# A change to a kernel

A Trainium2 kernel in raw Bass. Each change is traced through the code before it is run; then its result is given, and at the end why.

## The inputs

From the reference program:

~~~python
D_MODEL = 1024
BATCH = 1
SEQ = 256
DEPTH = 1
N_META = 16
EPS = 1e-6
SB_HEADS = 8
SB_HEAD_DIM = D_MODEL // 16
SB_WIDTH = SB_HEADS * SB_HEAD_DIM
SB_BLOCK = 128
GLA_HEADS = 4
GLA_DV = D_MODEL // 8
GLA_DK = GLA_DV // 2
GLA_WIDTH = GLA_HEADS * GLA_DV
GLA_KW = GLA_HEADS * GLA_DK
GLA_GATE_RANK = 16
GLA_TAU = 16.0
GLA_CHUNK = 64
MIX_WIDTH = SB_WIDTH + GLA_WIDTH
IN_SPLITS = [SB_WIDTH, SB_WIDTH, SB_WIDTH, GLA_KW, GLA_KW, GLA_WIDTH, GLA_WIDTH, GLA_GATE_RANK]
IN_COLS = sum(IN_SPLITS)
PEER_HEADS = 8
PEER_NKEYS = 128
PEER_TOPK = 16
PEER_QDIM = 128
PEER_HALF = PEER_QDIM // 2
N_EXPERTS = PEER_NKEYS * PEER_NKEYS
PEER_BLOCK = 256
N_HEADS = 8
HEAD_DIM = 128
ATTN_WIDTH = N_HEADS * HEAD_DIM
N_IDX_HEADS = 8
IDX_DIM = 64
TOPK_MAX = 256
CONV_WIDTH = D_MODEL
CONV_K = 3
D_FF = ((8 * D_MODEL // 3 + 255) // 256) * 256
Q_BLOCK = 128
IDX_SCALE = (N_IDX_HEADS ** -0.5) * (IDX_DIM ** -0.5)
PROJ_WIDTH = int(sum(_PROJ_SIZES))
_drawn_inputs = setup_inputs
def setup_inputs(seed=0):
    out = dict(first_inputs(seed))
    for name, value in second_inputs(seed + 1).items():
        if name != "x":
            out[name + "_2"] = value
    return out
def setup_inputs(seed=0):
    import zlib
    import numpy as np
    out = dict(_drawn_inputs(seed))
    spreads = {}
    factors = {'norm_ffn_g_2': 4.068, 'norm_final_g_2': 2.824}
    for name, (base, spread) in spreads.items():
        noise = np.random.default_rng([zlib.crc32(name.encode()), seed]).standard_normal(out[name].shape)
        drawn = base * np.exp(spread * noise) if base else spread * noise
        out[name] = __import__('jax').numpy.asarray(drawn.astype(out[name].dtype))
    for name, factor in factors.items():
        out[name] = (out[name] * factor).astype(out[name].dtype)
    return out
~~~

## The kernel

This version passes the check below. Parts that the changes do not touch are left out, as marked.

~~~python
import math
from contextlib import ExitStack
import numpy as np
import concourse.bass as bass
from concourse import mybir
F32 = mybir.dt.float32
F32R = mybir.dt.float32r
BF16 = mybir.dt.bfloat16
U32 = mybir.dt.uint32
ALU = mybir.AluOpType
ACT = mybir.ActivationFunctionType
AX = mybir.AxisListType
P = 128
D = 1024
C = D // P
META = 16
REAL = 256
T = META + REAL
EPS = 1e-6
SB_HEADS, SB_DIM = 8, 64
GLA_HEADS, GLA_DK, GLA_DV = 4, 64, 128
GLA_RANK, GLA_TAU = 16, 16.0
SUB = 16
SUBS = REAL // SUB
KEY_BUFS = 4
CLAMP = 40.0
PH, NKEYS, TOPK = 8, 128, 16
CHAINS = 2 * PH
SLOTS = CHAINS * TOPK
ROW = 2 * D
ROWS = 8
DIAGS = 4
SPREAD = TOPK + 8 * (TOPK - 1)
HEADS, HEAD_DIM = 8, 128
IDX_HEADS, IDX_DIM = 8, 64
# ... lines 36 to 38 left out
D_FF = ((8 * D // 3 + 255) // 256) * 256
# ... lines 40 to 42 left out
COLS = 128
# ... lines 44 to 46 left out
def stages():
# ... lines 48 to 51 left out
    first, at = {}, 0
    for name, n in counts:
        first[name] = at
        at += n
    return first, dict(counts), at
# ... lines 57 to 64 stand in the diff
SMALL_COLS = _at
KEYS_COLS = PH * NKEYS
KIWI_COLS = C * (2 * IDX_DIM + IDX_HEADS)
TILE0 = {}
_at = 0
for _name, _n in (("w_in_features", 16), ("w_in_values", 12), ("w_out", 8), ("w_peer_q", 8),
                  ("w_in_2_features", 44), ("w_in_2_values", 12),
                  ("w_in_2_gates", 16), ("w_conv_out_2", 8), ("w_attn_out_2", 8), ("w_out_2", 8), ("w_gate_up_2", 2 * FF)):
# ... lines 73 to 79 stand in the diff
        def sem(name):
            return ctx.enter_context(nc.semaphore(name))
        ps = ctx.enter_context(nc.psum_tensor("ps", [P, 8, 512], F32))
        work = sb("work", [P, NKEYS * REAL])
        ring = sb("ring", [P, RING, BLOCK])
        res = sb("res", [P, C, T])
        w_hi = sb("w_hi", [P, RING, BLOCK], F32R)
        w_lo = sb("w_lo", [P, RING, BLOCK], F32R)
        x_hi = sb("x_hi", [P, C * T], F32R)
        x_lo = sb("x_lo", [P, C * T], F32R)
        small = sb("small", [P, SMALL_COLS])
        ones = sb("ones", [P, P])
        eps = sb("eps", [P, 1])
# ... lines 93 to 98 stand in the diff
            return x[:, 0:C * n].rearrange("p (c t) -> p c t", c=C)
        x_parts = {n: (tokens_of(x_hi, n), tokens_of(x_lo, n)) for n in (T, REAL)}
        def view(name):
# ... lines 102 to 108 stand in the diff
            at, parts = 0, {}
            for name, n in sizes:
                parts[name] = work[:, at:at + n]
                if offsets is not None:
# ... lines 113 to 147 left out
        base = ROWS * ROW
        route = {}
        for name, n in (("qp", PH * REAL), ("sc", CHAINS * 2 * NKEYS), ("v", 2 * TOPK), ("cand", SPREAD),
                        ("tv", SLOTS), ("gate", SLOTS), ("sum", CHAINS), ("rsum", CHAINS), ("ix", 2 * TOPK),
# ... lines 152 to 161 stand in the diff
        expert = route["expert"].bitcast(U32)
        two = carve([("feat2", 60 * T), ("v2", 3 * D), ("kidup", T), ("wi", 16), ("score", 2 * T),
                     ("rel", 2 * T), ("selb", 2 * T), ("top8", 16), ("vis", 144), ("lm", 2 * T), ("pr", 2 * T),
                     ("stat", 4 * 16), ("pT", 2 * W), ("ya", C * REAL), ("yc", C * REAL),
# ... lines 166 to 175 left out
        ya = two["ya"].rearrange("p (c t) -> p c t", c=C)
# ... lines 177 to 182 left out
        outT = ffa["outT"].rearrange("p (c t) -> p c t", c=C)
        sq_late = work[:, NKEYS * REAL - C * T:]
        landed = [sem(f"landed{i}") for i in range(RING)]
        block_begun, w_hi_ready, w_lo_ready = sem("block_begun"), sem("w_hi_ready"), sem("w_lo_ready")
        x_hi_ready, x_lo_ready = sem("x_hi_ready"), sem("x_lo_ready")
        keys_landed, kiwi_landed = sem("keys_landed"), sem("kiwi_landed")
# ... lines 189 to 191 left out
        vec_step, act_step, pool_step = sem("vec_step"), sem("act_step"), sem("pool_step")
        tile_ready = sem("tile_ready")
        tile_taken = [sem(f"tile_taken{i}") for i in range(BANKS)]
        squares_ready, folded, sum_ready, root_ready, normed = (
# ... lines 196 to 199 left out
        kbd_ready, z0_ready, z_ready, z_taken, soft_ready, sp_ready, s_ready, d_ready, a_ready = (
            sem(n) for n in ("kbd_ready", "z0_ready", "z_ready", "z_taken", "soft_ready", "sp_ready",
                             "s_ready", "d_ready", "a_ready"))
        vbd_ready, sb_out_ready, sb_mixed, pe_used_sp = (
            sem(n) for n in ("vbd_ready", "sb_out_ready", "sb_mixed", "pe_used_sp"))
        z0_taken, qbd_zeroed = sem("z0_taken"), sem("qbd_zeroed")
        head_sq, head_sum, head_logged, head_rooted = (
            sem(n) for n in ("head_sq", "head_sum", "head_logged", "head_rooted"))
        q_exp_in, q_exp, q_decayed, k_exp, k_decayed, k_used = (
            sem(n) for n in ("q_exp_in", "q_exp", "q_decayed", "k_exp", "k_decayed", "k_used"))
        gla_masked, gla_meta_taken, gla_out_ready, silu_ready, gla_mixed = (
            sem(n) for n in ("gla_masked", "gla_meta_taken", "gla_out_ready", "silu_ready", "gla_mixed"))
        residual, meta_values_ready = sem("residual"), sem("meta_values_ready")
        key_scores_ready, key_scores_taken, tops_shifted, tops_exp, experts_chosen, gates_ready = (
            sem(n) for n in ("key_scores_ready", "key_scores_taken", "tops_shifted", "tops_exp",
                             "experts_chosen", "gates_ready"))
# ... lines 216 to 223 stand in the diff
            sem(n) for n in ("logits_ready", "masked_ready", "probs_ready", "probs_scaled",
                             "probs_turned", "turned_taken"))
        attn_ready, attn_taken, conv_ready, sigmoid_ready, conv_gated, mixed_ready = (
            sem(n) for n in ("attn_ready", "attn_taken", "conv_ready", "sigmoid_ready", "conv_gated",
                             "mixed_ready"))
        vis_ready = sem("vis_ready")
        X_MIX = 3
        X_CONV, X_ATTN, X_MIXED, X_FFN = X_MIX + 1, X_MIX + 2, X_MIX + 3, X_MIX + 4
        HIDDEN0 = 2 * (X_FFN + 1)
        def split_hi(act, b, turn=None):
# ... lines 234 to 239 left out
            nc.scalar.activation(w_hi[:, k, :], ring[:, k, :], ACT.Copy).then_inc(w_hi_ready, 1)
# ... lines 241 to 247 left out
        def operand_hi(act, n, src, ready, value, each=1, halves=(0, 1)):
            tokens = src.shape[2]
            for half in halves:
                if ready is not None:
                    act.wait_ge(ready, value + each * half)
                c = slice(4 * half, 4 * half + 4)
                nc.scalar.activation(x_parts[tokens][0][:, c, :], src[:, c, :], ACT.Copy).then_inc(x_hi_ready, 1)
        def operand_lo(dve, n, src, halves=(0, 1)):
            tokens = src.shape[2]
            for half in halves:
                dve.wait_ge(x_hi_ready, 2 * n + half + 1)
                c = slice(4 * half, 4 * half + 4)
                nc.vector.tensor_tensor(x_parts[tokens][1][:, c, :], src[:, c, :],
                                        x_parts[tokens][0][:, c, :].bitcast(F32),
                                        ALU.subtract).then_inc(x_lo_ready, 1)
# ... lines 263 to 268 left out
            eng.wait_ge(tile_taken[g % BANKS], g // BANKS + 1)
        def tiles_are_taken(eng, g):
# ... lines 271 to 277 stand in the diff
        @block.sync
        def _(sp):
            for piece in range(4):
                sp.dma_start(res[:, 2 * piece:2 * piece + 2, :].rearrange("p c t -> p (c t)"),
                             x_dram[:, 2 * T * piece:2 * T * (piece + 1)]).then_inc(x_landed[piece], 16)
            sp.dma_start(small[:, :], small_dram).then_inc(small_landed, 16)
# ... lines 284 to 289 stand in the diff
                    sp.dma_start(ring[:, k, :], stream[i * RING + k]).then_inc(landed[k], 16)
            for b in range(BLOCKS // RING * RING, BLOCKS):
# ... lines 292 to 298 stand in the diff
        @block.gpsimd
        def _(pool):
            g = nc.gpsimd
            for tile, value in ((ones[:, :], 1.0), (eps[:, :], EPS), (one["ones_t"], 1.0), (zeros[:, :], 0.0), (ident[:, :], 0.0),
# ... lines 303 to 334 left out
            for n in range(SLOTS):
                if n % TOPK == 0:
                    pool.wait_ge(experts_chosen, n // TOPK + 1)
                if n >= ROWS:
                    pool.wait_ge(row_used, n - ROWS + 1)
                g.indirect_dma_start(
# ... lines 341 to 347 stand in the diff
                            pattern=[[-1, META + P]], channel_multiplier=1).then_inc(vis_ready, 1)
            pool.wait_ge(sigmoid_ready, 1)
            for n in range(C):
                tile_is_taken(pool, TILE0["w_conv_out_2"] + n)
                g.tensor_tensor(yco[:, n, :], yco[:, n, :], feat2[:, GB + n, META:],
                                ALU.mult).then_inc(conv_gated, 1)
# ... lines 354 to 356 left out
        def _(pe):
            mm = nc.tensor.matmul
            def norm(k, tokens):
                pe.wait_ge(folded, k + 1)
                mm(ps[:, norm_bank(k), 0:tokens], ones[:, 0:P], var[:, 0:tokens], start=True,
                   stop=True).then_inc(sum_ready, 1)
            def parts_ready(b, turn=0):
                pe.wait_ge(w_lo_ready, turn * RING + (b + 1))
            def column_block(b, g, tokens, turn=0, tile_turn=None, owed=False, operand=None):
# ... lines 366 to 371 left out
                for n, (c, part) in enumerate(products):
# ... lines 373 to 376 left out
                    last = mm(out, w[:, k, c * P:(c + 1) * P], x[:, c, :], start=n == 0, stop=n == 3 * C - 1)
# ... lines 378 to 380 left out
            def columns(name, tokens, operand, owed=False):
                b0, g0, n = FIRST[name], TILE0[name], COUNT[name]
# ... lines 383 to 521 left out
            for j in range(2):
                last = mm(ps[:, 4 + j, :], ones[:, 0:P], one["sqh"][:, 512 * j:512 * j + 512],
# ... lines 524 to 530 left out
            def turn_tokens(t, bank):
                for c in range(C):
                    last = nc.tensor.transpose(ps[:, bank + c // 4, P * (c % 4):P * (c % 4) + P],
                                               xn2[:, c, P * t:P * t + P], ident[:, :])
                last.then_inc(x_turned, 1)
            def key_scores(h):
# ... lines 537 to 539 left out
                for half in range(2):
                    rows = slice(64 * half, 64 * half + 64)
                    for t in range(2):
                        at = REAL * (h % 2) + P * t
                        last = mm(ps[:, 4 + half, at:at + P], qp[rows, h, t * P:t * P + P],
                                  keys_w[rows, h, :], start=True, stop=True)
                last.then_inc(key_scores_ready, 1)
            pe.wait_ge(normed, 4)
            turn_tokens(0, 6)
            b0, g0 = FIRST["w_peer_q"], TILE0["w_peer_q"]
# ... lines 550 to 553 left out
                else:
                    key_scores(h - 1)
            key_scores(PH - 1)
# ... lines 557 to 582 stand in the diff
            xh4, xl4 = x_hi[:, 0:RING * REAL], x_lo[:, 0:RING * REAL]
            def row_block(b, turn=0, n=0):
                parts_ready(b, turn)
                pe.wait_ge(x_lo_ready, turn * RING + (n + 1))
                k = b % RING
                xh, xl = xh4[:, k * REAL:(k + 1) * REAL], xl4[:, k * REAL:(k + 1) * REAL]
                for n, (w, x) in enumerate([(w_hi, xh), (w_hi, xl), (w_lo, xh)]):
                    for m in range(C):
                        i = mm(ps[:, 4 + m // 2, 256 * (m % 2):256 * (m % 2) + 256], w[:, k, m * P:(m + 1) * P],
                               x, start=False, stop=True, skip_group_check=True)
                        if n == m == 0:
                            i.then_inc(block_begun, 1)
# ... lines 595 to 607 stand in the diff
                for c in range(C):
                    last = mm(ps[:, 5, 8 * t:8 * t + 8], xn[:, c, META + P * t:META + P * t + P],
                              kiwi_w[:, c, P:P + IDX_HEADS], start=c == 0, stop=c == C - 1)
            last.then_inc(kiwi_ready, 1)
            for n in range(16):
# ... lines 613 to 621 left out
                rows = slice(64 * (h % 2), 64 * (h % 2) + 64)
# ... lines 623 to 635 left out
            def attention_turn(n):
# ... lines 637 to 643 left out
                for c in range(t + 1):
                    last = nc.tensor.transpose(turned[:, P * (c + 1):P * (c + 2)],
                                               p[:, META + P * c:META + P * (c + 1)], ident[:, :])
                last.then_inc(probs_turned, 1)
            def attention_values(n):
# ... lines 649 to 653 left out
                cols = slice(P * h, P * h + P)
                mm(o, v2[0:META, 0, cols], pT[0:META, n % 2, 0:P], start=True, stop=False)
                for c in range(t + 1):
                    last = mm(o, v2[:, 1 + c, cols], pT[:, n % 2, P * (c + 1):P * (c + 2)], start=False,
                              stop=c == t)
                last.then_inc(attn_ready, 1)
            b0, g0 = FIRST["w_in_2_gates"], TILE0["w_in_2_gates"]
# ... lines 661 to 675 left out
                    attention_scores(n + 1)
            for n in range(2, 8):
# ... lines 678 to 684 stand in the diff
            with pe.Fori(0, turns) as i:
                for k in range(RING):
                    row_block(b0 + k, i, HIDDEN0 + k)
# ... lines 688 to 694 stand in the diff
            steps = [0]
            def link(ins):
                steps[0] += 1
                ins.then_inc(act_step, 1)
                act.wait_ge(act_step, steps[0])
            def square(src, sq, piece):
                c = slice(2 * piece, 2 * piece + 2)
                a(sq[:, c, :], src[:, c, :], ACT.Square).then_inc(squares_ready, 1)
# ... lines 703 to 709 stand in the diff
                act.wait_ge(tile_ready, turn + g + 1)
                a(out, bank_of(g)[0:rows, 0:tokens], ACT.Copy).then_inc(tile_taken[g % BANKS], 1)
            def ahead(b, turn=None):
                split_hi(act, b + LEAD, turn)
# ... lines 714 to 719 left out
            for piece in range(4):
                act.wait_ge(x_landed[piece], 16)
# ... lines 722 to 819 left out
            def top_exp(c):
                act.wait_ge(tops_shifted, c + 1)
                g = route["gate"][:, TOPK * c:TOPK * c + TOPK]
                a(g, g, ACT.Exp, accum_out=route["sum"][:, c:c + 1]).then_inc(tops_exp, 1)
            def coefficient(n):
                act.wait_ge(dotted, n + 1)
# ... lines 826 to 828 left out
                link(a(route["coef"][:, n:n + 1], route["gelu"][:, n:n + 1], ACT.Copy,
                       scale=route["gate"][:, n:n + 1]))
                if n >= DIAGS:
# ... lines 832 to 844 stand in the diff
            nc.scalar.preload_act_table_set("gelu_and_others")
            for n in range(SLOTS):
                c, s = n // TOPK, n % TOPK
                coefficient(n)
# ... lines 849 to 874 stand in the diff
            a(two["kidup"], ps[:, 4, 0:T], ACT.Copy).then_inc(kiwi_taken, 1)
            a(two["wi"], ps[:, 5, 0:16], ACT.Copy, scale=IDX_SCALE).then_inc(kiwi_taken, 1)
# ... lines 877 to 886 left out
            def probs(n):
# ... lines 888 to 891 left out
                a(pr[:, n % 2, 0:seen], lm[:, n % 2, 0:seen], ACT.Exp, bias=stat[:, 16 + n:17 + n],
                  accum_out=stat[:, 32 + n:33 + n]).then_inc(probs_ready, 1)
# ... lines 894 to 932 left out
            act.wait_ge(tile_ready, TILE0["w_out_2"])
            operand_hi(act, X_MIXED, ya, mixed_ready, 1)
            for n in range(8):
                ahead(FIRST["w_out_2"] + n)
                if n % 2:
# ... lines 938 to 945 stand in the diff
                for k in range(RING):
                    ahead(b0 + k, t)
                    if k < 2:
                        g = g0 + k
# ... lines 950 to 956 left out
            def row_operand(src, b, turn=None):
                ahead(b, turn)
                k = b % RING
                a(x_hi[:, k * REAL:(k + 1) * REAL], src, ACT.Copy).then_inc(x_hi_ready, 1)
            tiles_are_taken(act, g0 + 2 * FF)
            b0 = FIRST["w_down_2"]
            with act.Fori(0, FF // RING) as i:
                for k in range(RING):
                    row_operand(hidden[:, i * RING + k, :], b0 + k, i)
            for n in range(FF // RING * RING, FF):
                row_operand(hidden[:, n, :], b0 + n)
# ... lines 968 to 974 stand in the diff
            steps = [0]
            def link(ins):
                steps[0] += 1
                ins.then_inc(vec_step, 1)
# ... lines 979 to 985 stand in the diff
                if piece == 3:
# ... lines 987 to 993 stand in the diff
                        fold(k, sq, piece)
                for half in range(2):
                    c = slice(4 * half, 4 * half + 4)
                    link(tt(dst[:, c, :], src[:, c, :], small[:, at + 4 * half:at + 4 * half + 4].unsqueeze(2)
                            .broadcast_to([P, 4, n]), ALU.mult))
                dve.wait_ge(root_ready, k + 1)
                for half in range(2):
                    c = slice(4 * half, 4 * half + 4)
                    tt(dst[:, c, :], dst[:, c, :], rstd[:, 0:n].unsqueeze(1).broadcast_to([P, 4, n]),
                       ALU.mult).then_inc(normed, 1)
            def take(g, out, tokens, turn=0, rows=P):
                dve.wait_ge(tile_ready, turn + g + 1)
                v.tensor_copy(out, bank_of(g)[0:rows, 0:tokens]).then_inc(tile_taken[g % BANKS], 1)
            def ahead(b, turn=None):
                split_lo(dve, b + LEAD, turn)
# ... lines 1009 to 1130 left out
            def add_tiles(name, norm_id, sq):
                for n in range(8):
                    ahead(FIRST[name] + n)
                    g = TILE0[name] + n
                    dve.wait_ge(tile_ready, g + 1)
                    tt(res[:, n, META:], res[:, n, META:], bank_of(g)[:, 0:REAL], ALU.add).then_inc(
                        tile_taken[g % BANKS], 1)
                    if n % 2 == 0 and n:
                        fold(norm_id, sq, n // 2 - 1)
                fold(norm_id, sq, 3)
# ... lines 1141 to 1151 left out
            def settled():
                dve.wait_ge(vec_step, steps[0])
            def mark(ins):
                steps[0] += 1
                ins.then_inc(vec_step, 1)
# ... lines 1157 to 1225 left out
            def dot(n):
# ... lines 1227 to 1230 left out
                if n >= 2:
                    dve.wait_ge(dotted, n - 1)
                bank = (6, 0)[t]
                v.tensor_tensor_reduce(
                    R["product"][:, D * (n % 2):D * (n % 2) + D], gathered[:, n % ROWS, 0:D],
                    ps[:, bank:bank + 2, :].rearrange("p b n -> p (b n)"), 1.0, 0.0, ALU.mult, ALU.add,
                    R["dot"][:, n:n + 1]).then_inc(dotted, 1)
# ... lines 1238 to 1241 left out
                        route_step(0, step)
            for step in range(STEPS):
                route_step(1, step)
# ... lines 1245 to 1259 stand in the diff
                if c + 2 < CHAINS:
                    for step in ((0, 1), (2, 3))[s] if s < 2 else (s + 2,):
# ... lines 1262 to 1285 stand in the diff
            for t in range(2):
                seen = META + P * (t + 1)
                for h in range(IDX_HEADS):
# ... lines 1289 to 1293 left out
                    ts(out, ps[:, 4 + n % 2, 0:seen], 0.0, two["wi"][:, n:n + 1], ALU.max,
                       ALU.mult).then_inc(idx_taken, 1)
# ... lines 1296 to 1315 left out
            at = SMALL["conv"][0]
# ... lines 1317 to 1361 left out
            for n in range(8):
# ... lines 1363 to 1367 left out
                dve.wait_ge(tile_taken[g % BANKS], g // BANKS + 1)
                dve.wait_ge(conv_gated, n + 1)
                i = tt(ya[:, n, :], yc[:, n, :], yco[:, n, :], ALU.add)
# ... lines 1371 to 1378 stand in the diff
                for k in range(RING):
                    ahead(b0 + k, i)
                    if k > 1:
                        g = g0 + k
                        dve.wait_ge(tile_taken[(g - 2) % BANKS], i + ((g - 2) // BANKS + 1))
                        dve.wait_ge(tile_ready, i * RING + (g + 1))
                        tt(hidden[:, i * 2 + (k - 2), :], bank_of(g)[:, 0:REAL], sg[:, k - 2, :],
                           ALU.mult).then_inc(tile_taken[g % BANKS], 1)
            def row_operand(src, n, b, turn=None):
                k, t = b % RING, 0 if turn is None else turn
                dve.wait_ge(x_hi_ready, t * RING + (n + 1))
                part = slice(k * REAL, (k + 1) * REAL)
                tt(x_lo[:, part], src, x_hi[:, part].bitcast(F32), ALU.subtract).then_inc(x_lo_ready, 1)
                ahead(b, turn)
            b0 = FIRST["w_down_2"]
            with dve.Fori(0, FF // RING) as i:
                for k in range(RING):
# ... lines 1396 to 1404 stand in the diff
def rows_to_blocks(w):
    return w.reshape(-1, P, BLOCK)
def kernel(**inputs):
# ... lines 1408 to 1410 left out
    w1, w2 = a["w_in"][0], a["w_in_2"][0]
    o1 = np.cumsum([0, 512, 512, 512, 256, 256, 512, 512, 16])
    o2 = np.cumsum([0, 1024, 1024, 1024, 512, 64, 8, 1024, 1024, 1024, 1024, 1024])
    def cut(w, o, *ids):
        return np.concatenate([w[:, o[i]:o[i + 1]] for i in ids], axis=1)
    gate = a["w_gate_2"][0].reshape(D, FF // 2, 1, 2 * COLS)
    up = a["w_up_2"][0].reshape(D, FF // 2, 1, 2 * COLS)
    gate_up = np.concatenate([gate, up], axis=2).reshape(D, 2 * D_FF)
    stream = np.concatenate([
# ... lines 1420 to 1432 left out
    assert stream.shape == (BLOCKS, P, BLOCK)
    def features(w):
        return w.reshape(C, P, -1).transpose(1, 0, 2).reshape(P, -1)
# ... lines 1436 to 1445 stand in the diff
        "conv": a["conv_w_2"][0].reshape(CONV_K * C, P).T,
    }
    small = np.concatenate([parts[k].reshape(P, n) for k, (_, n) in SMALL.items()], axis=1)
    tokens = np.concatenate([a["meta_tokens"], a["x"][0]])
# ... lines 1450 to 1461 stand in the diff
~~~

## The check

Each version is built for the chip and then run in the instruction-level simulator with its race detector on. The run must end, and the outputs must be finite and agree with the reference within bounds. A version can fail by a data race, a semaphore race, a deadlock, NaN or inf, wrong values, a read of memory that it has not written, or a refusal by the build. The simulator fills memory that was never written with NaN and refuses most reads of bytes that still belong to an earlier tile.

## Change 1, to the kernel above

~~~diff
--- before.py
+++ after.py
@@ -57,8 +57,8 @@
 FIRST, COUNT, BLOCKS = stages()
 SMALL = {}
 _at = 0
-for _name, _n in (("glr", C * GLA_RANK), ("meta_2", C * META), ("gate_up", GLA_HEADS * GLA_DK), ("norm1", C), ("norm2", C),
-                  ("norm_f", C), ("norm_mix", C), ("norm_ffn", C), ("norm_final", C), ("sb_norm", 4),
+for _name, _n in (("glr", C * GLA_RANK), ("gate_up", GLA_HEADS * GLA_DK), ("norm1", C), ("norm2", C),
+                  ("norm_ffn", C), ("norm_final", C), ("sb_norm", 4),
                   ("gla_norm", 4), ("b_gate", 2), ("conv", CONV_K * C)):
     SMALL[_name] = (_at, _n)
     _at += _n
@@ -73,7 +73,7 @@
     TILE0[_name] = _at
     _at += _n
 BANKS = 4
-def build(nc, stream, rows_dram, small_dram, keys_dram, kiwi_dram, x_dram, out_dram):
+def build(nc, stream, rows_dram, small_dram, keys_dram, kiwi_dram, x_dram, gain_rows_dram, meta_2_dram, out_dram):
     with ExitStack() as ctx:
         def sb(name, shape, dt=F32):
             return ctx.enter_context(nc.sbuf_tensor(name, shape, dt))
@@ -93,6 +93,9 @@
         zeros = sb("zeros", [P, P])
         ident = sb("ident", [P, P])
         iota = sb("iota", [P, NKEYS])
+        gain_rows = sb("gain_rows", [P, 2 * D])
+        gain_f, gain_mix = gain_rows[:, 0:D], gain_rows[:, D:2 * D]
+        meta_tok = sb("meta_tok", [META, D])
         spare = sb("spare", [P, 2 * T])
         var, rstd = spare[:, 0:T], spare[:, T:2 * T]
         def tokens_of(x, n):
@@ -102,7 +105,6 @@
             at, n = SMALL[name]
             return small[:, at:at + n]
         glr_w = view("glr").rearrange("p (c n) -> p c n", c=C)
-        meta_2 = view("meta_2").rearrange("p (c t) -> p c t", c=C)
         gate_up_w = view("gate_up")
         one_at = {}
         def carve(sizes, offsets=None):
@@ -152,10 +154,10 @@
                         ("pos", TOPK), ("hi", TOPK), ("lo", TOPK), ("af", TOPK), ("bf", TOPK), ("row1", TOPK),
                         ("eq1", TOPK * TOPK), ("eq2", TOPK * TOPK), ("i1", TOPK), ("i2", TOPK),
                         ("expert", SLOTS), ("dot", SLOTS), ("gelu", SLOTS), ("coef", SLOTS),
-                        ("diag", DIAGS * P), ("product", 2 * D), ("ytok", D)):
+                        ("diag", DIAGS * P), ("product", 2 * D), ("scaled", D), ("normed", D), ("stats", 24)):
             route[name] = work[:, base:base + n]
             base += n
-        assert base <= one_at["keys"], base
+        assert base <= one_at["sq"], base
         qp = route["qp"].rearrange("p (h t) -> p h t", h=PH)
         sc = route["sc"].rearrange("p (c n) -> p c n", c=CHAINS)
         diag = route["diag"].rearrange("p (d n) -> p d n", d=DIAGS)
@@ -216,8 +218,11 @@
         row_landed = [sem(f"row_landed{i}") for i in range(ROWS)]
         row_used, dotted, diag_ready, x_turned = (
             sem(n) for n in ("row_used", "dotted", "diag_ready", "x_turned"))
-        y_summed, y_taken, y_turned, y_ready = (
-            sem(n) for n in ("y_summed", "y_taken", "y_turned", "y_ready"))
+        gains_landed = sem("gains_landed")
+        tok_scaled, tok_rooted, tok_kept, tok_normed, tok_turned, kept_turned, tok_squared = (
+            sem(n) for n in ("tok_scaled", "tok_rooted", "tok_kept", "tok_normed", "tok_turned", "kept_turned", "tok_squared"))
+        early_hi, early_lo, xn_copied = sem("early_hi"), sem("early_lo"), sem("xn_copied")
+        y_ready = sem("y_ready")
         kiwi_ready, kiwi_taken, idx_ready, idx_taken = (
             sem(n) for n in ("kiwi_ready", "kiwi_taken", "idx_ready", "idx_taken"))
         logits_ready, masked_ready, probs_ready, probs_scaled, probs_turned, turned_taken = (
@@ -271,7 +276,7 @@
             for bank in range(BANKS):
                 eng.wait_ge(tile_taken[bank], (g - bank + BANKS - 1) // BANKS)
         def norm_bank(k):
-            return 2 if k in (2, 5) else 7
+            return 2 if k == 3 else 7
         def bank_of(g):
             return ps[:, g % BANKS, :]
         block = ctx.enter_context(nc.Block())
@@ -284,6 +289,8 @@
             for b in range(RING):
                 sp.dma_start(ring[:, b, :], stream[b]).then_inc(landed[b], 16)
             sp.dma_start(one["keys"], keys_dram).then_inc(keys_landed, 16)
+            sp.dma_start(gain_rows[:, :], gain_rows_dram).then_inc(gains_landed, 16)
+            sp.dma_start(meta_tok[:, :], meta_2_dram).then_inc(gains_landed, 16)
             with sp.Fori(1, BLOCKS // RING) as i:
                 for k in range(RING):
                     sp.wait_ge(w_lo_ready, i * RING + (k + 1 - RING))
@@ -292,7 +299,7 @@
                 sp.wait_ge(w_lo_ready, b + 1 - RING)
                 sp.dma_start(ring[:, b % RING, :], stream[b]).then_inc(landed[b % RING], 16)
             for half in range(2):
-                sp.wait_ge(normed, 2 * 5 + half + 1)
+                sp.wait_ge(normed, 2 * 3 + half + 1)
                 part = slice(half * 4 * REAL, (half + 1) * 4 * REAL)
                 sp.dma_start(out_dram[:, part], outT.rearrange("p c t -> p (c t)")[:, part]).then_inc(stored, 16)
             sp.wait_ge(stored, 32)
@@ -341,7 +348,7 @@
                     out=gathered[:, n % ROWS, :], out_offset=None, in_=rows_dram,
                     in_offset=bass.IndirectOffsetOnAxis(ap=expert[:, n:n + 1], axis=0)
                 ).then_inc(row_landed[n % ROWS], 16)
-            pool.wait_ge(y_ready, 1)
+            pool.wait_ge(dotted, SLOTS)
             g.memset(two["vis"], 0.0).then_inc(pool_step, 1)
             pool.wait_ge(pool_step, 4)
             g.affine_select(out=two["vis"], in_=two["vis"], compare_op=ALU.is_ge, fill=NEG, base=META,
@@ -557,26 +564,52 @@
             tiles_are_taken(pe, g0 + PH)
             turn_tokens(1, 0)
             X_BANK, Y_BANK = (6, 0), (4, 2)
+            def open_rows(t):
+                for c in range(C):
+                    mm(ps[:, Y_BANK[t] + c // 4, P * (c % 4):P * (c % 4) + P],
+                       res[:, c, META + P * t:META + P * t + P], ident[:, :], start=c % 4 == 0, stop=False,
+                       skip_group_check=True)
             def add_row(n):
                 t, k = n // (SLOTS // 2), n % (SLOTS // 2)
                 pe.wait_ge(diag_ready, n + 1)
                 for j in range(2):
                     last = mm(ps[:, Y_BANK[t] + j, :], diag[:, n % DIAGS, :],
                               gathered[:, n % ROWS, D + 512 * j:D + 512 * j + 512],
-                              start=k == 0, stop=k == SLOTS // 2 - 1)
+                              start=False, stop=k == SLOTS // 2 - 1, skip_group_check=True)
                 last.then_inc(row_used, 1)
-            def turn_sums(t, done):
-                pe.wait_ge(y_taken, 2 * t + 2)
+            def turn_normed(half, at):
+                pe.wait_ge(tok_normed, at)
+                for c in range(4 * half, 4 * half + 4):
+                    last = nc.tensor.transpose(ps[:, 6 + half, P * (c % 4):P * (c % 4) + P],
+                                               route["normed"][:, P * c:P * c + P], ident[:, :])
+                last.then_inc(tok_turned, 1)
+            def turn_meta():
+                pe.wait_ge(tok_normed, 3)
+                pe.wait_ge(xn_copied, 2)
+                pe.wait_ge(early_lo, 2)
                 for c in range(C):
-                    last = nc.tensor.transpose(ps[:, X_BANK[t] + c // 4, P * (c % 4):P * (c % 4) + P],
-                                               route["ytok"][:, P * c:P * c + P], ident[:, :])
-                last.then_inc(done, 1)
+                    last = nc.tensor.transpose(ps[:, 6, META * c:META * c + META],
+                                               route["normed"][0:META, P * c:P * c + P], ident[0:META, 0:META])
+                last.then_inc(tok_turned, 1)
+            def turn_kept(t):
+                pe.wait_ge(tok_kept, t + 1)
+                for c in range(C):
+                    last = nc.tensor.transpose(ps[:, 4 + c // 4, P * (c % 4):P * (c % 4) + P],
+                                               route["scaled"][:, P * c:P * c + P], ident[:, :])
+                last.then_inc(kept_turned, 1)
             pe.wait_ge(key_scores_taken, PH)
+            open_rows(0)
             for n in range(SLOTS):
+                if n == SLOTS // 2:
+                    open_rows(1)
                 add_row(n)
-                if n == SLOTS // 2 + 4:
-                    turn_sums(0, y_turned)
-            turn_sums(1, y_ready)
+                if n == SLOTS // 2 + 18:
+                    turn_normed(0, 1)
+                    turn_normed(1, 2)
+                elif n == SLOTS // 2 + 20:
+                    turn_kept(0)
+                elif n == SLOTS // 2 + 26:
+                    turn_meta()
             def open_sums():
                 for n in range(4):
                     mm(ps[:, 4 + n, :], zeros[:, :], res[:, 0:2, 0:REAL], start=True, stop=True)
@@ -595,13 +628,19 @@
             def close_sums():
                 mm(ps[:, 7, 0:1], zeros[:, :], ones[:, 0:1], start=False, stop=True,
                    skip_group_check=True).then_inc(y_ready, 1)
-            norm(2, REAL)
-            norm(3, T)
+            pe.wait_ge(early_hi, 3)
+            pe.wait_ge(early_lo, 3)
+            for half in range(2):
+                turn_normed(half, 4 + half)
             b0, g0 = FIRST["w_in_2_features"], TILE0["w_in_2_features"]
             for n in range(4):
                 column_block(b0 + n, g0 + n, T, operand=X_MIX if n == 0 else None)
+                if n == 0:
+                    turn_kept(1)
             xn = tokens_of(sq_late, T)
             pe.wait_ge(kiwi_landed, 16)
+            pe.wait_ge(xn_copied, 5)
+            pe.wait_ge(residual, 4)
             for c in range(C):
                 mm(ps[:, 4, 0:T], kiwi_w[:, c, 0:P], xn[:, c, :], start=c == 0, stop=c == C - 1)
             for t in range(2):
@@ -678,7 +717,7 @@
                 column_block(FIRST["w_conv_out_2"] + n, TILE0["w_conv_out_2"] + n, REAL)
             columns("w_attn_out_2", REAL, X_ATTN)
             columns("w_out_2", REAL, X_MIXED)
-            norm(4, REAL)
+            norm(2, REAL)
             columns("w_gate_up_2", REAL, X_FFN)
             open_sums()
             b0, turns = FIRST["w_down_2"], FF // RING
@@ -688,7 +727,7 @@
             for k in range(turns * RING, FF):
                 row_block(b0 + k, 0, HIDDEN0 + k)
             close_sums()
-            norm(5, REAL)
+            norm(3, REAL)
         @block.scalar
         def _(act):
             a = nc.scalar.activation
@@ -703,7 +742,7 @@
             def root(k):
                 nc.scalar.preload_act_table_set("natural_log_exp_and_others")
                 act.wait_ge(sum_ready, k + 1)
-                n = T if k in (0, 3) else REAL
+                n = T if k == 0 else REAL
                 link(a(rstd[:, 0:n], ps[:, norm_bank(k), 0:n], ACT.Ln, scale=1.0 / D, bias=eps[:, 0:1]))
                 a(rstd[:, 0:n], rstd[:, 0:n], ACT.Exp, scale=-0.5).then_inc(root_ready, 1)
             def take(g, out, tokens, turn=0, rows=P):
@@ -832,13 +871,41 @@
                     act.wait_ge(row_used, n - DIAGS + 1)
                 a(diag[:, n % DIAGS, :], ident[:, :], ACT.Copy,
                   scale=route["coef"][:, n:n + 1]).then_inc(diag_ready, 1)
-            def take_sums(t):
-                act.wait_ge(row_used, SLOTS // 2 * (t + 1))
-                if t:
-                    act.wait_ge(y_turned, 1)
-                for j in range(2):
-                    a(route["ytok"][:, 512 * j:512 * j + 512], ps[:, (4, 2)[t] + j, :],
-                      ACT.Copy).then_inc(y_taken, 1)
+            stats = route["stats"].rearrange("p (t k) -> p t k", t=3)
+            def token_squares(t):
+                act.wait_ge(tok_scaled, t + 1)
+                link(a(route["qp"][:, 0:D].rearrange("p (b n) -> p b n", b=2), ps[:, (4, 2)[t]:(4, 2)[t] + 2, :],
+                       ACT.Square, scale=D ** -0.5, accum_out=stats[:, t, 0:1]))
+            def first_root(t):
+                link(a(stats[:, t, 2:3], stats[:, t, 0:1], ACT.Ln, bias=eps[:, 0:1]))
+                link(a(stats[:, t, 3:4], stats[:, t, 2:3], ACT.Exp, scale=-1.0))
+                link(a(stats[:, t, 4:5], stats[:, t, 2:3], ACT.Copy, scale=-0.5))
+            def second_root(t):
+                act.wait_ge(tok_squared, t + 1)
+                link(a(stats[:, t, 5:6], stats[:, t, 1:2], ACT.Ln, scale=stats[:, t, 3:4], bias=eps[:, 0:1]))
+                a(stats[:, t, 6:7], stats[:, t, 5:6], ACT.Exp, scale=-0.5,
+                  bias=stats[:, t, 4:5]).then_inc(tok_rooted, 1)
+                a(stats[:, t, 7:8], stats[:, t, 2:3], ACT.Exp, scale=-0.5).then_inc(tok_rooted, 1)
+            def meta_root():
+                act.wait_ge(gains_landed, 32)
+                link(a(route["qp"][0:META, D:2 * D], meta_tok[:, :], ACT.Square, scale=D ** -0.5,
+                       accum_out=stats[0:META, 2, 0:1]))
+                link(a(stats[0:META, 2, 2:3], stats[0:META, 2, 0:1], ACT.Ln, bias=eps[0:META, 0:1]))
+                a(stats[0:META, 2, 6:7], stats[0:META, 2, 2:3], ACT.Exp, scale=-0.5).then_inc(tok_rooted, 1)
+            xn_late = tokens_of(sq_late, T)
+            def turned_part(half, tokens):
+                n = tokens.stop - tokens.start
+                if n == META:
+                    return ps[:, 6, 0:C * META].rearrange("p (c t) -> p c t", c=C), slice(0, C)
+                return ps[:, 6 + half, :].rearrange("p (c t) -> p c t", c=4), slice(4 * half, 4 * half + 4)
+            def part_hi(at, half, tokens, signal):
+                src, c = turned_part(half, tokens)
+                act.wait_ge(tok_turned, at)
+                a(x_parts[T][0][:, c, tokens], src, ACT.Copy).then_inc(signal, 1)
+            def part_copy(half, tokens, signal, at):
+                act.wait_ge(signal, at)
+                src, c = turned_part(half, tokens)
+                a(xn_late[:, c, tokens], src, ACT.Copy).then_inc(xn_copied, 1)
             act.wait_ge(consts, CONSTS)
             for c in range(2):
                 top_exp(c)
@@ -849,26 +916,40 @@
                 if s == 12 and c + 2 < CHAINS:
                     nc.scalar.preload_act_table_set("natural_log_exp_and_others")
                     top_exp(c + 2)
+                    if n == SLOTS // 2 + 12:
+                        meta_root()
+                        first_root(0)
+                        second_root(0)
                     nc.scalar.preload_act_table_set("gelu_and_others")
                 if n == SLOTS // 2 + 3:
-                    take_sums(0)
-            take_sums(1)
+                    token_squares(0)
+                elif n == SLOTS // 2 + 20:
+                    for half in range(2):
+                        part_hi(1 + half, half, slice(META, META + P), early_hi)
+                elif n == SLOTS // 2 + 23:
+                    for half in range(2):
+                        part_copy(half, slice(META, META + P), early_lo, half + 1)
+                elif n == SLOTS // 2 + 28:
+                    part_hi(3, 0, slice(0, META), early_hi)
+                elif n == SLOTS // 2 + 31:
+                    part_copy(0, slice(0, META), early_lo, 3)
+            nc.scalar.preload_act_table_set("natural_log_exp_and_others")
+            token_squares(1)
+            first_root(1)
+            second_root(1)
+            act.dma_start(two["ya"][:, 0:KIWI_COLS], kiwi_dram).then_inc(kiwi_landed, 16)
+            for half in range(2):
+                part_hi(4 + half, half, slice(META + P, T), x_hi_ready)
+            b0, g0 = FIRST["w_in_2_features"], TILE0["w_in_2_features"]
+            ahead(b0)
+            for half in range(2):
+                part_copy(half, slice(META + P, T), x_lo_ready, 2 * X_MIX + half + 1)
+            ahead(b0 + 1)
             sq = tokens_of(sq_late, T)
             sq_r = tokens_of(sq_late, REAL)
-            act.wait_ge(y_ready, 1)
-            act.dma_start(two["ya"][:, 0:KIWI_COLS], kiwi_dram).then_inc(kiwi_landed, 16)
-            for piece in range(4):
-                act.wait_ge(residual, piece + 1)
-                square(res[:, :, META:], sq_r, piece)
-            root(2)
-            for piece in range(4):
-                act.wait_ge(normed, 2 * 2 + piece // 2 + 1)
-                square(res, sq, piece)
-            root(3)
-            operand_hi(act, X_MIX, sq, normed, 2 * 3 + 1)
-            b0, g0 = FIRST["w_in_2_features"], TILE0["w_in_2_features"]
             for n in range(4):
-                ahead(b0 + n)
+                if n > 1:
+                    ahead(b0 + n)
                 take(g0 + n, feat2[:, n, :], T)
             ahead(b0 + 4)
             act.wait_ge(kiwi_ready, 1)
@@ -938,8 +1019,8 @@
                     tile_is_taken(act, TILE0["w_out_2"] + n - 1)
                     tile_is_taken(act, TILE0["w_out_2"] + n)
                     square(res[:, :, META:], sq_r, n // 2)
-            root(4)
-            operand_hi(act, X_FFN, tokens_of(sq_late, REAL), normed, 2 * 4 + 1)
+            root(2)
+            operand_hi(act, X_FFN, tokens_of(sq_late, REAL), normed, 2 * 2 + 1)
             b0, g0 = FIRST["w_gate_up_2"], TILE0["w_gate_up_2"]
             def gate_tiles(turn=None):
                 t = 0 if turn is None else turn
@@ -968,7 +1049,7 @@
             for piece in range(4):
                 act.wait_ge(residual, 4 + piece + 1)
                 square(res[:, :, META:], sq_r, piece)
-            root(5)
+            root(3)
         @block.vector
         def _(dve):
             v = nc.vector
@@ -979,7 +1060,7 @@
                 dve.wait_ge(vec_step, steps[0])
             tt, ts, stt = v.tensor_tensor, v.tensor_scalar, v.scalar_tensor_tensor
             def fold(k, sq, piece):
-                n = T if k in (0, 3) else REAL
+                n = T if k == 0 else REAL
                 dve.wait_ge(squares_ready, 4 * k + piece + 1)
                 if piece:
                     link(tt(sq[:, 0:2, :], sq[:, 0:2, :], sq[:, 2 * piece:2 * piece + 2, :], ALU.add))
@@ -987,7 +1068,7 @@
                     tt(var[:, 0:n], sq[:, 0, :], sq[:, 1, :], ALU.add).then_inc(folded, 1)
                     dve.wait_ge(folded, k + 1)
             def norm(k, src, gain, dst, sq=None):
-                n = T if k in (0, 3) else REAL
+                n = T if k == 0 else REAL
                 at = SMALL[gain][0]
                 for piece in range(4):
                     if sq is not None:
@@ -1245,15 +1326,44 @@
             for c in range(2):
                 gates(c, 0)
                 gates(c, 1)
-            def add_turned(t, bank, signal):
-                for m in range(4):
-                    r = res[:, 2 * m:2 * m + 2, META + P * t:META + P * t + P]
-                    i = tt(r, r, ps[:, bank + m // 2, 256 * (m % 2):256 * (m % 2) + 256].rearrange(
-                        "p (c t) -> p c t", c=2), ALU.add)
-                    if signal is None:
-                        mark(i)
-                    else:
-                        i.then_inc(signal, 1)
+            stats = route["stats"].rearrange("p (t k) -> p t k", t=3)
+            xn_late = tokens_of(sq_late, T)
+            def scale_sums(t):
+                dve.wait_ge(row_used, SLOTS // 2 * (t + 1))
+                dve.wait_ge(gains_landed, 32)
+                tt(R["scaled"], ps[:, (4, 2)[t]:(4, 2)[t] + 2, :].rearrange("p b n -> p (b n)"), gain_f,
+                   ALU.mult).then_inc(tok_scaled, 1)
+            def square_scaled(t):
+                dve.wait_ge(tok_scaled, t + 1)
+                v.tensor_tensor_reduce(R["normed"], R["scaled"], R["scaled"], 1.0 / D, 0.0, ALU.mult, ALU.add,
+                                       stats[:, t, 1:2]).then_inc(tok_squared, 1)
+            def norm_tokens(t):
+                dve.wait_ge(tok_rooted, (2, 4)[t])
+                for half in range(2):
+                    cols = slice(512 * half, 512 * half + 512)
+                    stt(R["normed"][:, cols], R["scaled"][:, cols], stats[:, t, 6:7], gain_mix[:, cols], ALU.mult,
+                        ALU.mult).then_inc(tok_normed, 1)
+            def keep_tokens(t):
+                dve.wait_ge(tok_rooted, (3, 5)[t])
+                dve.wait_ge(tok_normed, (2, 5)[t])
+                ts(R["scaled"], R["scaled"], stats[:, t, 7:8], None, ALU.mult).then_inc(tok_kept, 1)
+            def norm_meta():
+                dve.wait_ge(tok_rooted, 1)
+                dve.wait_ge(tok_turned, 2)
+                stt(R["normed"][0:META, :], meta_tok[:, :], stats[0:META, 2, 6:7], gain_mix[0:META, :], ALU.mult,
+                    ALU.mult).then_inc(tok_normed, 1)
+            def part_lo(half, tokens, ready, at, signal):
+                if tokens.stop == META:
+                    src, c = ps[:, 6, 0:C * META].rearrange("p (c t) -> p c t", c=C), slice(0, C)
+                else:
+                    src, c = ps[:, 6 + half, :].rearrange("p (c t) -> p c t", c=4), slice(4 * half, 4 * half + 4)
+                dve.wait_ge(ready, at)
+                tt(x_parts[T][1][:, c, tokens], src, x_parts[T][0][:, c, tokens].bitcast(F32),
+                   ALU.subtract).then_inc(signal, 1)
+            def take_kept(t, half):
+                dve.wait_ge(kept_turned, t + 1)
+                v.tensor_copy(res[:, 4 * half:4 * half + 4, META + P * t:META + P * t + P],
+                              ps[:, 4 + half, :].rearrange("p (c t) -> p c t", c=4)).then_inc(residual, 1)
             for n in range(SLOTS):
                 c, s = n // TOPK, n % TOPK
                 dot(n)
@@ -1262,24 +1372,44 @@
                         route_step(c + 2, step)
                 if c and c + 1 < CHAINS and s in (2, 3):
                     gates(c + 1, s - 2)
-                if n == SLOTS // 2 + 8:
-                    dve.wait_ge(y_turned, 1)
-                    add_turned(0, 6, None)
+                k = n - SLOTS // 2
+                if k == 3:
+                    scale_sums(0)
+                elif k == 5:
+                    square_scaled(0)
+                elif k == 16:
+                    norm_tokens(0)
+                elif k == 18:
+                    keep_tokens(0)
+                elif k == 21:
+                    part_lo(0, slice(META, META + P), early_hi, 1, early_lo)
+                elif k == 22:
+                    part_lo(1, slice(META, META + P), early_hi, 2, early_lo)
+                elif k == 24:
+                    norm_meta()
+                elif k == 26:
+                    take_kept(0, 0)
+                elif k == 27:
+                    take_kept(0, 1)
+                elif k == 30:
+                    part_lo(0, slice(0, META), early_hi, 3, early_lo)
             def add_sums(n):
                 dve.wait_ge(y_ready, n)
                 for m in range(4):
                     r = res[:, 2 * m:2 * m + 2, META:]
                     tt(r, r, ps[:, 4 + m, :].rearrange("p (c t) -> p c t", c=2), ALU.add).then_inc(residual, 1)
-            dve.wait_ge(y_ready, 1)
-            settled()
-            add_turned(1, 0, residual)
-            link(v.tensor_copy(res[:, :, 0:META], meta_2))
-            dve.wait_ge(residual, 4)
-            norm(2, res[:, :, META:], "norm_f", res[:, :, META:], tokens_of(sq_late, REAL))
-            norm(3, res, "norm_mix", tokens_of(sq_late, T), tokens_of(sq_late, T))
-            operand_lo(dve, X_MIX, tokens_of(sq_late, T))
+            scale_sums(1)
+            square_scaled(1)
+            norm_tokens(1)
             b0, g0 = FIRST["w_in_2_features"], TILE0["w_in_2_features"]
-            for n in range(5):
+            for half in range(2):
+                part_lo(half, slice(META + P, T), x_hi_ready, 2 * X_MIX + half + 1, x_lo_ready)
+            ahead(b0)
+            keep_tokens(1)
+            ahead(b0 + 1)
+            for half in range(2):
+                take_kept(1, half)
+            for n in range(2, 5):
                 ahead(b0 + n)
             dve.wait_ge(kiwi_taken, 2)
             dve.wait_ge(vis_ready, 1)
@@ -1371,8 +1501,8 @@
                 if n % 4 == 3:
                     i.then_inc(mixed_ready, 1)
             operand_lo(dve, X_MIXED, ya)
-            add_tiles("w_out_2", 4, tokens_of(sq_late, REAL))
-            norm(4, res[:, :, META:], "norm_ffn", tokens_of(sq_late, REAL))
+            add_tiles("w_out_2", 2, tokens_of(sq_late, REAL))
+            norm(2, res[:, :, META:], "norm_ffn", tokens_of(sq_late, REAL))
             operand_lo(dve, X_FFN, tokens_of(sq_late, REAL))
             b0, g0 = FIRST["w_gate_up_2"], TILE0["w_gate_up_2"]
             with dve.Fori(0, FF // 2) as i:
@@ -1396,9 +1526,9 @@
                     row_operand(hidden[:, i * RING + k, :], HIDDEN0 + k, b0 + k, i)
             for n in range(FF // RING * RING, FF):
                 row_operand(hidden[:, n, :], HIDDEN0 + n, b0 + n)
-            add_sums(2)
+            add_sums(1)
             dve.wait_ge(residual, 8)
-            norm(5, res[:, :, META:], "norm_final", outT, tokens_of(sq_late, REAL))
+            norm(3, res[:, :, META:], "norm_final", outT, tokens_of(sq_late, REAL))
 def columns_to_blocks(w):
     n = w.shape[1]
     return w.reshape(C, P, n // COLS, COLS).transpose(2, 1, 0, 3).reshape(n // COLS, P, BLOCK)
@@ -1436,10 +1566,9 @@
     ki, wi = cut(w2, o2, 4), cut(w2, o2, 5)
     keys = np.concatenate([a["sub_keys1"][0].transpose(2, 0, 1), a["sub_keys2"][0].transpose(2, 0, 1)])
     parts = {
-        "glr": features(cut(w1, o1, 7)), "meta_2": features(a["meta_tokens_2"].T),
+        "glr": features(cut(w1, o1, 7)),
         "gate_up": np.concatenate([a["w_gate_up"][0]] * (P // GLA_RANK)),
         "norm1": features(a["norm1_g"][0]), "norm2": features(a["norm2_g"][0]),
-        "norm_f": features(a["norm_f_g"]), "norm_mix": features(a["norm_mix_g_2"][0]),
         "norm_ffn": features(a["norm_ffn_g_2"][0]), "norm_final": features(a["norm_final_g_2"]),
         "sb_norm": a["sb_norm_g"][0].reshape(4, P).T, "gla_norm": a["gla_norm_g"][0].reshape(4, P).T,
         "b_gate": a["b_gate_up"][0].reshape(2, P).T,
@@ -1450,12 +1579,15 @@
     arrays = {"stream": stream, "rows": np.concatenate([a["expert_u"][0], a["expert_v"][0]], axis=1), "small": np.ascontiguousarray(small),
               "keys": np.ascontiguousarray(keys.reshape(P, -1)),
               "kiwi": np.ascontiguousarray(features(np.concatenate([ki, ki, wi], axis=1))),
+              "gain_rows": np.ascontiguousarray(np.broadcast_to(
+                  np.concatenate([a["norm_f_g"], a["norm_mix_g_2"][0]]), (P, 2 * D))),
+              "meta_2": a["meta_tokens_2"],
               "tokens": np.ascontiguousarray(features(tokens.T))}
     nc = bacc.Bacc("TRN2", target_bir_lowering=False, num_devices=1,
                    dynamic_dma_scratch_size=2048)
     dram = {k: nc.dram_tensor(f"in_{k}", v.shape, F32, kind="ExternalInput").ap() for k, v in arrays.items()}
     out = nc.dram_tensor("out_dram", (P, C * REAL), F32, kind="ExternalOutput").ap()
-    build(nc, dram["stream"], dram["rows"], dram["small"], dram["keys"], dram["kiwi"], dram["tokens"], out)
+    build(nc, dram["stream"], dram["rows"], dram["small"], dram["keys"], dram["kiwi"], dram["tokens"], dram["gain_rows"], dram["meta_2"], out)
     r = run_bass_kernel_spmd(nc, [{f"in_{k}": v for k, v in arrays.items()}], core_ids=[0])
     got = r.results[0]["out_dram"]
     return np.ascontiguousarray(got.reshape(P, C, REAL).transpose(2, 1, 0)).reshape(1, REAL, D)
~~~

### Trace

1. The diff, in order.
   - SMALL loses `meta_2`, `norm_f`, `norm_mix`. `gain_rows` [P, 2048] and `meta_tok` [16, 1024] are new SBUF.
   - `route` drops `ytok`, gains `scaled`, `normed`, `stats`; the assert now names `sq`.
   - Semaphores `y_summed`, `y_taken`, `y_turned` go; `gains_landed`, seven `tok_*`/`kept_turned`, `early_hi`, `early_lo`, `xn_copied` come.
   - `norm_bank`, norm ids 4 and 5 become 2 and 3; old norms 2 and 3 go.
   - SP gets two loads. Pool waits on `dotted` instead of `y_ready`.
   - PE seeds banks 4,5 and 2,3 with `res`, and transposes to 6,7 and 4,5.
   - ACT and DVE do the double norm per token, split operands from PSUM, and write `res` back.
   - The host packs the two new arrays.

2. Space per partition. `ring`, `w_hi`, `w_lo` hold four blocks of 1024 if RING is 4, as the names `xh4` and `hidden[:, i * 2 + (k - 2), :]` imply: 49152 bytes. `work` 131072, `res` 8704, `x_hi` and `x_lo` 17408, `small` 450 columns = 1800, four 128-column constants 2048, `eps` 4, `spare` 2176, new 8192 + 4096, DMA scratch 2048. Sum 226700. The Trainium skill's SBUF page gives 224 KiB = 229376 active bytes; 2676 remain.

3. Does `route` still fit? It starts at 16384; `qp` ends 18432, `sc` 22528, `expert` 24168, `diag` 25448, `product` 27496, `scaled` 28520, `normed` 29544, `stats` 29568. `sq_late` starts at 32768 - 2176 = 30592, so `xn_late` is clear of it. `one_at["sq"]` is on left-out lines. Overlap with `keys` would be harmless in time: `scaled` is written only after `row_used` 128, and PE issues its rows after every `key_scores`.

4. Seeding. `open_rows` uses `start=c % 4 == 0`, so c=0 clears bank 4 and c=1..3 find clear bits and overwrite their own columns; c=4 does bank 5. `add_row` then has `start=False` everywhere and accumulates. The product `res.T @ ident` is tokens by features, the shape of the row sums. PE waits `key_scores_taken, PH` before banks 4,5, and `tiles_are_taken` covers 2,3. The bits behave as required.

5. The arithmetic. `stats` 0 is mean(y²), 2 its log, 3 the inverse, 4 is -0.5 log; 1 is mean((y·gain_f)²). `second_root` forms log(stats1·stats3 + eps), then exp(-0.5·that + stats4): the product of both roots. `normed` = scaled·that·gain_mix; `keep_tokens` uses exp(-0.5·log), giving the first norm. Both are the old quantities. Meta takes one norm with `gain_mix`. `link` separates each dependent ACT read.

6. Counts. `tok_rooted`: meta 1, t=0 gives 2 and 3, t=1 gives 4 and 5; waits 1, (2,4), (3,5) agree. `tok_normed`: 2, 3, 5; PE waits 1, 2, 3, 4, 5. `tok_turned`: 1, 2, 3, 4, 5, matching `part_hi`. `xn_copied`: 2, 3, 5; PE waits 2 and 5. `residual` reaches 4 after four `take_kept`, then 8 in `add_sums(1)`; `y_ready` is now raised only by `close_sums`, to 1. `x_hi_ready` and `x_lo_ready` continue at 7, 8 because X_MIX is 3. The norm ids 0..3 stay dense, so `squares_ready` 4k+piece+1 and `normed` 2k+half+1 hold.

7. Can the interleaving in the slot loop stall? At n=131 ACT waits `tok_scaled` 1; DVE gives it at k=3 after dot(131), which needs gather 131, hence `row_used` 124, and after its own wait for `row_used` 128. At n=140 (s=12, c=8) ACT needs `tok_squared` 1 from k=5. DVE at k=16 needs root 2, supplied at ACT n=140. PE turns after add_row(146), needing `tok_normed` from k=16; ACT n=148 takes that; DVE k=21 follows dot(149). ACT n=151 waits `early_lo` 2 from k=22. DVE k=24 feeds PE n=154, whose other waits, `xn_copied` 2 and `early_lo` 2, came from ACT 151 and DVE k=22. ACT 156 feeds DVE k=30, which feeds ACT 159. Every supplier precedes its consumer.

8. The tail. DVE: `scale_sums(1)` needs row 256, then squares, then waits root 4 from ACT, whose `token_squares(1)` needs `tok_scaled` 2. PE transposes, ACT makes both high halves before `ahead(b0)`, DVE both low halves before its own `ahead(b0)`. Suppose `ahead(b0)` needs block b0 begun: PE then needs only those halves and `early_lo` 3. `turn_kept(1)` precedes block b0+1 and needs `tok_kept` 2, which DVE issues before `ahead(b0 + 1)`. No cycle.

9. Reuse of `scaled` and `normed`. `keep_tokens(0)` overwrites `scaled` after `tok_normed` 2. PE reads it, and `take_kept(0)` waits `kept_turned` 1 before `scale_sums(1)`. `norm_meta` waits `tok_turned` 2. Before `square_scaled(1)` overwrites `normed`, DVE at k=30 waited `early_hi` 3, which ACT raises after `tok_turned` 3. Writes of `normed` by squares then norm are separated by `tok_squared` and the root.

10. PSUM sharing. DVE reads bank 6 only after `early_hi` 1, when ACT is on bank 7; `part_copy` on 6 waits `early_lo` 1. Does the final `turn_normed(0, 4)` overwrite bank 6 while ACT's meta `part_copy` reads it? PE waits `early_hi` 3 and `early_lo` 3, not `xn_copied` 3. But it also waits `diag_ready` 256 and `tok_normed` 4, both signalled behind ACT instructions after that copy at n=159; the Trainium skill's PSUM page calls the ScalarE queue strict FIFO, and the ACT link waits in between stand after it too. The meta copy is behind. Banks 4,5 reused by `turn_kept(1)` follow `take_kept(0)`; kiwi waits `residual` 4.

11. Earlier writes into shared `work`. `vis` sits at 21328..21472 inside `sc`; route steps precede the last dot, so `dotted` 256 covers it. The kiwi load at 23392..24480 covers most of `eq1`, `eq2`, `i1`, `i2`, `expert`, `dot` and some `gelu`; ACT issues it after `tok_squared` 2, past all DVE route work and landed gathers, and `gelu` reads are linked. Does dropping the meta copy into `res` lose anything? The printed later uses of `res` take `META:`; `xn_late` gets its 16 meta columns from the transposes.

12. Operand legality. PSUM is touched only by PE, ACT and DVE; each DVE op takes at most one PSUM input. The meta transpose is 16 partitions with a 16×16 identity. `gains_landed` is waited only at its full 32 by both readers.

13. Forecast: no fault follows from the printed lines. The riskiest access is the rewrite of bank 6 by the last `turn_normed`, closed by `tok_normed` 4 behind `tok_rooted` 4. The unseen `one_at["sq"]` and the narrow space leave some doubt.

Verdict before the run: it passes the check (chance of passing: 81 in 100).

### Result

The version passed the check. It also gave the right result on a Trainium2 chip.

## Why change 1 passed

A near version failed with a data race:

~~~text
PsumBankConflict: PSUM bank conflict (core 0): Activation READ(ps) and the earlier DVE READ(ps) both use PSUM bank 4, partitions 0-31, and nothing orders them: the earlier instruction is DVE instruction #776 and engine Activation is only synchronized with DVE instructions through #772.
Prior Instruction I-10318 : DVE TensorTensor wait:S[gains_landed]>=32 out=[dt.float32@work_set+27496:[[32768, 128], [1, 1024]]] in=[dt.float32@ps_set+2048:[[4096, 128], [1, 1024]], dt.float32@gain_rows_set:[[2048, 128], [1, 1024]]] op=AluOpType.mult  update:S[tok_scaled]++1
[cut]
~~~

From that version to this one (the hunks that bear on the fault; 7 others are left out):

~~~diff
--- before.py
+++ after.py
@@ -873,13 +873,8 @@
                   scale=route["coef"][:, n:n + 1]).then_inc(diag_ready, 1)
             stats = route["stats"].rearrange("p (t k) -> p t k", t=3)
-            def token_squares(t, k):
-                src = ps[:, (4, 2)[t]:(4, 2)[t] + 2, :] if k == 0 else route["scaled"].rearrange(
-                    "p (b n) -> p b n", b=2)
-                if k == 0:
-                    act.wait_ge(row_used, SLOTS // 2 * (t + 1))
-                else:
-                    act.wait_ge(tok_scaled, t + 1)
-                link(a(route["normed"].rearrange("p (b n) -> p b n", b=2), src, ACT.Square, scale=D ** -0.5,
-                       accum_out=stats[:, t, k:k + 1]))
+            def token_squares(t):
+                act.wait_ge(tok_scaled, t + 1)
+                link(a(route["qp"][:, 0:D].rearrange("p (b n) -> p b n", b=2), ps[:, (4, 2)[t]:(4, 2)[t] + 2, :],
+                       ACT.Square, scale=D ** -0.5, accum_out=stats[:, t, 0:1]))
             def first_root(t):
                 link(a(stats[:, t, 2:3], stats[:, t, 0:1], ACT.Ln, bias=eps[:, 0:1]))
@@ -907,5 +903,6 @@
                 act.wait_ge(tok_turned, at)
                 a(x_parts[T][0][:, c, tokens], src, ACT.Copy).then_inc(signal, 1)
-            def part_copy(half, tokens):
+            def part_copy(half, tokens, signal, at):
+                act.wait_ge(signal, at)
                 src, c = turned_part(half, tokens)
                 a(xn_late[:, c, tokens], src, ACT.Copy).then_inc(xn_copied, 1)
@@ -926,20 +923,18 @@
                     nc.scalar.preload_act_table_set("gelu_and_others")
                 if n == SLOTS // 2 + 3:
-                    token_squares(0, 0)
-                elif n == SLOTS // 2 + 5:
-                    token_squares(0, 1)
+                    token_squares(0)
                 elif n == SLOTS // 2 + 20:
                     for half in range(2):
                         part_hi(1 + half, half, slice(META, META + P), early_hi)
-                elif n == SLOTS // 2 + 22:
+                elif n == SLOTS // 2 + 23:
                     for half in range(2):
-                        part_copy(half, slice(META, META + P))
+                        part_copy(half, slice(META, META + P), early_lo, half + 1)
                 elif n == SLOTS // 2 + 28:
                     part_hi(3, 0, slice(0, META), early_hi)
-                    part_copy(0, slice(0, META))
+                elif n == SLOTS // 2 + 31:
+                    part_copy(0, slice(0, META), early_lo, 3)
             nc.scalar.preload_act_table_set("natural_log_exp_and_others")
-            token_squares(1, 0)
+            token_squares(1)
             first_root(1)
-            token_squares(1, 1)
             second_root(1)
             act.dma_start(two["ya"][:, 0:KIWI_COLS], kiwi_dram).then_inc(kiwi_landed, 16)
~~~

The easiest place to break is the double read of banks 4 and 5 once row 127 is summed. `scale_sums(0)` makes DVE read them as `ps[:, (4, 2)[t]:(4, 2)[t] + 2, :]`, and `token_squares(0)` makes ACT read the same banks. Both follow slot 131, and both are reads, so no data dependence orders them.

The deciding rule is in the Trainium skill's PSUM page and in the message alike: two engines on one bank and quadrant collide, ScalarE read with VectorE read included.

What holds is `act.wait_ge(tok_scaled, t + 1)`, since `scale_sums` raises `tok_scaled` on its own completion. In the near version, with `k == 0`, ACT waited only `row_used`, which PE raises. The message names DVE #776, an `ALU.mult` writing `work` at 27496 (`scaled`) and reading `ps` from 2048, bank 4, so t = 0. ACT was synchronized only through #772, likely the dot behind `coefficient`. The ACT instruction is printed without an id; `token_squares(0, 0)` is likely.

The same edit makes `part_copy` wait `early_lo` or `x_lo_ready`, so ACT's second read of banks 6 and 7 follows DVE's `part_lo` read. No run shows that pair failing. The near version on a chip: not run.

The trace in hindsight. The forecast was right. One sentence of step 11 is false: not every printed later use of `res` takes `META:`, since `open_sums` reads `res[:, 0:2, 0:REAL]`, meta columns included. It multiplies them by `zeros`, and those columns were loaded with the tokens, so the dropped copy still loses nothing.

Step 10 decided most of it: it tested read against read on banks 6 and 7 and closed that with `early_lo`. It did not test the pair that the near run broke, DVE and ACT on banks 4 and 5. Step 7 quoted the closing wait, "ACT waits `tok_scaled` 1", but only to look for a stall.

Step 3 left `one_at["sq"]` open, and step 2 supposed RING is 4; the pass settles that the assert held and that the space sufficed. Step 8 supposed what `ahead` waits for, and 23392 in step 11 rests on the unprinted W.

To carry over. When a change lets ScalarE and VectorE both read a PSUM bank that TensorE has filled, check that one reader waits on the other's semaphore. A shared wait on the producer leaves the two reads unordered.
